# A change to a kernel

A Trainium2 kernel in Tile. Each change is traced through the code before it is run; then its result is given, and at the end why.

## The inputs

From the reference program:

~~~python
D_MODEL = 1024
BATCH = 1
SEQ = 512
DEPTH = 2
GRID_W = 64
CTX_LEN = 256
CONV_W = 512
CONV_K = 31
CONV_GROUPS = 8
RWKV_W = D_MODEL - CONV_W
HEAD = 64
N_HEADS = RWKV_W // HEAD
DECAY_RANK = 64
ICLR_RANK = 64
GATE_RANK = 160
SHIFT_K = 3
CONV_IN = 2 * CONV_W
RWKV_IN = 3 * RWKV_W + DECAY_RANK + ICLR_RANK + GATE_RANK
IN_COLS = CONV_IN + RWKV_IN
D_FF = -(-8 * D_MODEL // (3 * 256)) * 256
RMS_EPS = 1e-6
LN_EPS = 1e-5
GN_EPS = 64e-5
DECAY_SCALE = 0.606531
kernel_name = "hybrid_conformer_rwkv7_dit"
_drawn_inputs = setup_inputs
def setup_inputs(seed: int = 0) -> dict:
    key = jax.random.key(seed)
    ks = iter(jax.random.split(key, 40))
    def nrm(shape, scale):
        return jax.random.normal(next(ks), shape, jnp.float32) * scale
    L = DEPTH
    shift_base = jnp.array([0.25, 1.0, 0.25], jnp.float32)[None, :, None]
    return {
        "x": nrm((BATCH, SEQ, D_MODEL), 1.0),
        "c": nrm((BATCH, D_MODEL), 1.0),
        "ctx": nrm((BATCH, CTX_LEN, D_MODEL), 1.0),
        "c_ctx": nrm((D_MODEL,), 1.0),
        "ada_w": nrm((L, D_MODEL, 6 * D_MODEL), 0.5 * D_MODEL ** -0.5),
        "ada_b": nrm((L, 6 * D_MODEL), 0.02),
        "norm1_g": 1.0 + nrm((L, D_MODEL), 0.02),
        "norm2_g": 1.0 + nrm((L, D_MODEL), 0.02),
        "w_in": nrm((L, D_MODEL, IN_COLS), D_MODEL ** -0.5),
        "conv_w": nrm((L, CONV_K, CONV_W), CONV_K ** -0.5),
        "conv_b": nrm((L, CONV_W), 0.02),
        "cnorm_g": 1.0 + nrm((L, CONV_W), 0.02),
        "cnorm_b": nrm((L, CONV_W), 0.02),
        "shift_w": shift_base + nrm((L, SHIFT_K, RWKV_IN), 0.1),
        "decay_b0": jax.random.uniform(next(ks), (L, 2, RWKV_W), jnp.float32, -6.0, 0.0),
        "decay_up": nrm((L, 2, DECAY_RANK, RWKV_W), 0.5 * DECAY_RANK ** -0.5),
        "iclr_b0": nrm((L, 2, RWKV_W), 0.5),
        "iclr_up": nrm((L, 2, ICLR_RANK, RWKV_W), 0.5 * ICLR_RANK ** -0.5),
        "k_k": 0.85 + nrm((L, RWKV_W), 0.05),
        "k_a": 1.0 + nrm((L, RWKV_W), 0.05),
        "g_up": nrm((L, GATE_RANK, RWKV_W), GATE_RANK ** -0.5),
        "r_k": nrm((L, RWKV_W), 0.1),
        "gn_g": 1.0 + nrm((L, RWKV_W), 0.02),
        "gn_b": nrm((L, RWKV_W), 0.02),
        "w_out": nrm((L, D_MODEL, D_MODEL), D_MODEL ** -0.5),
        "ffn_wg": nrm((L, D_MODEL, D_FF), D_MODEL ** -0.5),
        "ffn_wu": nrm((L, D_MODEL, D_FF), D_MODEL ** -0.5),
        "ffn_wd": nrm((L, D_FF, D_MODEL), D_FF ** -0.5),
        "final_g": 1.0 + nrm((D_MODEL,), 0.02),
    }
def setup_inputs(seed=0):
    import zlib
    import numpy as np
    out = dict(_drawn_inputs(seed))
    spreads = {}
    factors = {'norm1_g': 5.126,
     'norm2_g': 18.586,
     'conv_b': 61.704,
     'cnorm_g': 200.0,
     'cnorm_b': 200.0,
     'decay_up': 6.745,
     'k_k': 83.153,
     'k_a': 14.927,
     'gn_g': 200.0,
     'gn_b': 200.0,
     'final_g': 7.297,
     'c_ctx': 4.996}
    for name, (base, spread) in spreads.items():
        noise = np.random.default_rng([zlib.crc32(name.encode()), seed]).standard_normal(out[name].shape)
        drawn = base * np.exp(spread * noise) if base else spread * noise
        out[name] = __import__('jax').numpy.asarray(drawn.astype(out[name].dtype))
    for name, factor in factors.items():
        out[name] = (out[name] * factor).astype(out[name].dtype)
    return out
~~~

## The kernel

This version passes the check below. Parts that the changes do not touch are left out, as marked.

~~~python
from contextlib import ExitStack
from itertools import chain as chain_
import numpy as np
import concourse.bass as bass
import concourse.tile as tile
from concourse import mybir
from concourse._compat import with_exitstack
F32 = mybir.dt.float32
F32R = mybir.dt.float32r
U8 = mybir.dt.uint8
AF = mybir.ActivationFunctionType
ALU = mybir.AluOpType
PSUM = bass.MemoryType.PSUM
D = 1024
SX, SC = 512, 256
T = SX + SC
DEPTH = 2
CONV_W, CONV_K = 512, 31
RW = 512
# ... lines 20 to 22 left out
C = 64
NCH = T // C
# ... lines 25 to 27 left out
PRM = {}
for _n, _w in (("ada_b", 48), ("n1", 8), ("n2", 8), ("conv_w", 4 * CONV_K), ("conv_b", 4), ("cn_g", 4),
               ("cn_b", 4), ("shift", 15 * 3), ("db", 8), ("ib", 8), ("k_k", 4), ("k_a", 4), ("r_k", 4),
               ("gn_g", 4), ("gn_b", 4)):
    PRM[_n] = (_o, _w)
    _o += _w
NPRM = _o
NCST = 128 * 4 + 2 + 256
O1 = 1024 + 3 * RW
WIN = [("wl", O1, 128)]
for _p in range(4):
    WIN += [(f"r{_p}", 1024 + 128 * _p, 128), (f"k{_p}", 1536 + 128 * _p, 128), (f"v{_p}", 2048 + 128 * _p, 128)]
# ... lines 40 to 45 stand in the diff
def _consts():
    ident = np.eye(128, dtype=np.float32)
    ones = np.full((128, 128), 1.0 / D, np.float32)
    blk = np.kron(np.eye(2), np.ones((64, 64))).astype(np.float32)
    cen = (np.eye(128) - blk / 64).astype(np.float32)
    sel = np.zeros((128, 2), np.float32)
    for j in range(4):
        sel[32 * j, 0] = sel[32 * j + 1, 1] = 1.0
    i, t = np.arange(64)[:, None], np.arange(64)[None, :]
    mb = np.concatenate([-1.0 * (i < t), 1.0 * (i <= t)], 1).astype(np.float32)
    mk = np.concatenate([i < t, i <= t], 1).astype(np.float32)
    gm = np.stack([np.concatenate([mk, mb], 0), np.concatenate([mb, mk], 0)], 1)
    gm = gm.reshape(128, 256)
    lm = []
    for s in LEVELS:
        low = ((i // (2 * s) == t // (2 * s)) & ((i // s) % 2 == 1) & ((t // s) % 2 == 0)).astype(np.float32)
        lm += [np.tile(low, (2, 1)), np.tile(low.T, (2, 1))]
    return np.ascontiguousarray(np.concatenate([ident, ones, blk, cen, sel, gm] + lm, 1))
def _cols(v):
    return v.reshape(-1, 128).T
def _pack(i):
    x = {}
    a = {k: np.asarray(v) for k, v in i.items()}
    x["xT"] = np.concatenate([a["x"][0], a["ctx"][0]], 0).T.reshape(8, 128, T)
    prm = np.zeros((128, DEPTH, NPRM), np.float32)
    for l in range(DEPTH):
# ... lines 72 to 76 left out
        put("n1", _cols(a["norm1_g"][l]))
        put("n2", _cols(a["norm2_g"][l]))
        put("conv_w", a["conv_w"][l].reshape(CONV_K, 4, 128).transpose(2, 1, 0).reshape(128, -1))
# ... lines 80 to 83 left out
        for n in range(13):
            sh[:, n, :] = a["shift_w"][l][:, 128 * n:128 * n + 128].T
        for n in range(2):
            sh[:80, 13 + n, :] = a["shift_w"][l][:, 1664 + 80 * n:1744 + 80 * n].T
        put("shift", sh.reshape(128, 45))
        put("db", _cols(a["decay_b0"][l].reshape(-1)))
        put("ib", _cols(a["iclr_b0"][l].reshape(-1)))
        for n, s in (("k_k", "k_k"), ("k_a", "k_a"), ("r_k", "r_k"), ("gn_g", "gn_g"), ("gn_b", "gn_b")):
            put(n, _cols(a[s][l]))
    x["prm"] = prm.reshape(128, -1)
    x["cvec"] = np.stack([_cols(a["c"][0]), _cols(a["c_ctx"]), _cols(a["final_g"])], 2).reshape(128, 24)
    x["ada"] = a["ada_w"].reshape(DEPTH, 8, 128, 48, 128).transpose(0, 3, 2, 1, 4).reshape(DEPTH, 48, 128, 1024)
    w = a["w_in"].reshape(DEPTH, 8, 128, -1)
    x["win"] = np.concatenate(
        [w[..., c:c + n].transpose(0, 2, 1, 3).reshape(DEPTH, 128, 8 * n) for _, c, n in WIN], 2)
    lr = np.zeros((DEPTH, 4, 128, 2, 2, 128), np.float32)
    lr[:, :, 0:64, :, 0] = a["decay_up"].reshape(DEPTH, 2, 64, 4, 128).transpose(0, 3, 2, 1, 4)
# ... lines 101 to 107 stand in the diff
    f0, parts = 0, []
    for nf in FPARTS:
        parts.append(wd[:, f0:f0 + nf].transpose(0, 2, 3, 1, 4).reshape(DEPTH, 128, 8 * nf * 128))
        f0 += nf
    x["wd"] = np.concatenate(parts, 2)
# ... lines 113 to 126 stand in the diff
@with_exitstack
def net(ctx: ExitStack, tc: tile.TileContext, I, out):
    nc = tc.nc
    V, A, PE, G = nc.vector, nc.scalar, nc.tensor, nc.gpsimd
    cp = ctx.enter_context(tc.tile_pool(name="cp", bufs=1))
    lp = ctx.enter_context(tc.tile_pool(name="lp", bufs=1))
    hp = ctx.enter_context(tc.tile_pool(name="hp", bufs=16))
    wp = ctx.enter_context(tc.tile_pool(name="wp", bufs=WRAW))
    wh_p = ctx.enter_context(tc.tile_pool(name="wh", bufs=WRAW))
    pd = ctx.enter_context(tc.tile_pool(name="pd", bufs=3, space=PSUM))
    pw = ctx.enter_context(tc.tile_pool(name="pw", bufs=3, space=PSUM))
    pc_ = ctx.enter_context(tc.tile_pool(name="pc", bufs=2, space=PSUM))
    dr = ctx.enter_context(tc.tile_pool(name="dr", bufs=1, space=bass.MemoryType.DRAM))
    uid = [0]
    def nm(s):
        uid[0] += 1
        return f"{s}_{uid[0]}"
    tps = [None, None]
    def open_tmp(bufs):
        tps[0] = ExitStack()
        tps[1] = tps[0].enter_context(tc.tile_pool(name=nm("tp"), bufs=bufs))
    def tmp_(s="t"):
        return tps[1].tile([128, T], F32, tag="t", name=nm(s))
    xp = [None, None]
    def open_x(l):
        xp[0] = ExitStack()
        xp[1] = xp[0].enter_context(tc.tile_pool(name=f"x{l}", bufs=9))
    def close_x():
        xp[0].close()
    def xtile():
        return xp[1].tile([128, T], F32, tag="x", name=nm("x"))
    def bank(tag="w"):
        pool = {"d": pd, "w": pw, "c": pc_}[tag]
        return pool.tile([128, 512], F32, tag=tag, name=nm("p" + tag))
    def act(out, in_, func=AF.Copy, **k):
        A.activation(out=out, in_=in_, func=func, **k)
    def stt(out, in0, scalar, in1, op0, op1, **k):
        V.scalar_tensor_tensor(out=out, in0=in0, scalar=scalar, in1=in1, op0=op0, op1=op1, **k)
    def tt(out, a, b, op):
        V.tensor_tensor(out=out, in0=a, in1=b, op=op)
    def ts(out, a, s1, s2_, op0=ALU.mult, op1=ALU.add):
        V.tensor_scalar(out=out, in0=a, scalar1=s1, scalar2=s2_, op0=op0, op1=op1)
    def mm(out, lhsT, rhs, start=True, stop=True):
        PE.matmul(out=out, lhsT=lhsT, rhs=rhs, start=start, stop=stop)
    def soon():
        return tc.high_priority(60)
    def run(steps):
        for _ in steps:
# ... lines 175 to 193 stand in the diff
    one65 = cp.tile([128, 4, 65], F32, name="one65")
    V.memset(one65, 1.0)
    V.memset(one65[:, :, 0:1], 0.0)
    xs = []
# ... lines 198 to 204 stand in the diff
    cth = cp.tile([128, 8, 2], F32, name="cth")
    act(cth, cvec[:, :, 0:2], AF.Tanh, scale=0.5)
    stt(cth, cth, 1.0, cvec[:, :, 0:2], ADD, MUL)
    ts(cs[:, :, 0:2], cth, 0.5, 0.0)
    def ada_load(l, g, pool, bufs):
# ... lines 210 to 235 stand in the diff
        return [(0, SX)] + ([(SX, T)] if ncol == T else [])
    def banks(ncol, tag="d"):
        return [(bank(tag), a, b) for a, b in segs(ncol)]
    def dense(ps, w, m, acts):
        hi, lo = w
        nk = len(acts)
        for k, (ah, al) in enumerate(acts):
            for n, (wt, at) in enumerate(((hi, ah), (hi, al), (lo, ah))):
                for pt, a, b in ps:
                    mm(pt[:m, 0:b - a], wt[:, m * k:m * k + m], at.bitcast(F32R)[:, a:b],
                       k == 0 and n == 0, k == nk - 1 and n == 2)
            yield
    def hilo(src, ncol, pool=None):
        if pool is None:
            h, l = (hp.tile([128, T], F32, tag="h", name=nm("h")) for _ in range(2))
        else:
            h, l = (pool.tile([128, T], F32, tag="m", name=nm("mid")) for _ in range(2))
        act(h.bitcast(F32R)[:, :ncol], src[:, :ncol])
        tt(l.bitcast(F32R)[:, :ncol], src[:, :ncol], h[:, :ncol], SUB)
        return h, l
    def colsum(lhsT, src, ncol, tag="d"):
        ps = banks(ncol, tag)
        for pt, a, b in ps:
            mm(pt[:, 0:b - a], lhsT, src[:, a:b])
        return ps
    def rsqrt(dst, ps, bias):
        for pt, a, b in ps:
            act(dst[:, a:b], pt[:, 0:b - a], AF.Ln, bias=bias)
        n = ps[-1][2]
        act(dst[:, :n], dst[:, :n], AF.Exp, scale=-0.5)
    def rms(ncol):
        acc = tmp_("acc")
        act(acc[:, :ncol], xs[0][:, :ncol], AF.Square)
        for k in range(1, 8):
# ... lines 270 to 281 stand in the diff
            tt(t[:, :ncol], xs[k][:, :ncol], r[:, :ncol], MUL)
            for i, (c0, c1) in enumerate(segs(ncol)):
                act(t[:, c0:c1], t[:, c0:c1], AF.Identity, scale=s[:, k, i:i + 1], bias=b[:, k, i:i + 1])
            res.append(hilo(t, ncol))
        return res
    def shifted(ps, n, m, l, t):
        o = l * NPRM + PRM["shift"][0] + 3 * n
        w = [prm[:m, o + j:o + j + 1] for j in range(3)]
        for pt, a, b in ps:
            act(t[:m, a:b], pt[:m, 0:b - a], AF.Copy, scale=w[1])
            stt(t[:m, a + 1:b], pt[:m, 0:b - a - 1], w[0], t[:m, a + 1:b], MUL, ADD)
            stt(t[:m, a:b - 1], pt[:m, 1:b - a], w[2], t[:m, a:b - 1], MUL, ADD)
        return t
    def gn(src, ncol, e, g, b):
        pc = colsum(cen, src, ncol, "w")
        y = tmp_("gy")
        for pt, c0, c1 in pc:
            act(y[:, c0:c1], pt[:, 0:c1 - c0])
        sq = tmp_("gsq")
        act(sq[:, :ncol], y[:, :ncol], AF.Square, scale=0.125)
        yield
        pv = colsum(blk, sq, ncol, "w")
        rsqrt(sq, pv, e)
        tt(y[:, :ncol], y[:, :ncol], sq[:, :ncol], MUL)
        ts(y[:, :ncol], y[:, :ncol], g, b)
        return sq, y
# ... lines 308 to 327 stand in the diff
        def load():
            if len(raws) < len(todo):
                l, _, g = todo[len(raws)]
# ... lines 331 to 351 stand in the diff
        def pcol(n, j=0):
            o = l * NPRM + PRM[n][0] + j
            return prm[:, o:o + 1]
        der = lp.tile([128, 36], F32, tag="der", name=nm("der"))
        o = l * NPRM
        ts(der[:, 0:16], prm[:, o + PRM["db"][0]:o + PRM["db"][0] + 16], 0.5, 0.0)
        ts(der[:, 16:20], prm[:, o + PRM["k_a"][0]:o + PRM["k_a"][0] + 4], 0.5, 0.0)
        ts(der[:, 20:24], prm[:, o + PRM["k_a"][0]:o + PRM["k_a"][0] + 4], -0.5, 1.0)
# ... lines 360 to 370 stand in the diff
        xs = None
        close_x()
        tps[0].close()
        open_tmp(2)
        mctx = ExitStack()
        s2 = mctx.enter_context(tc.tile_pool(name=f"s2_{l}", bufs=2))
        s1 = mctx.enter_context(tc.tile_pool(name=f"s1_{l}", bufs=1))
# ... lines 378 to 395 stand in the diff
            ps = banks(ncol)
            col = n0
            for pt, a, b in ps:
                for k in range(8):
                    for n in range(npass(name)):
                        mm(pt[:m, 0:b - a], w[n // 2][:, m * k:m * k + m], h[k][n % 2].bitcast(F32R)[:, a:b],
                           k == 0 and n == 0, k == 7 and n == npass(name) - 1)
                        col += b - a
                        if col >= PCOL:
# ... lines 405 to 410 stand in the diff
                act(t[0:64, :ncol], t[0:64, :ncol], AF.Tanh)
                u["wl"] = t
# ... lines 413 to 419 stand in the diff
            elif name[:2] == "cg":
                t = mt("z", 2)
                for pt, a, b in ps:
                    act(t[:, a:b], pt[:, 0:b - a], AF.Tanh, scale=0.5)
                u[name] = t
            else:
                z = u.pop(f"cg{p}")
                for pt, a, b in ps:
                    stt(z[:, a:b], z[:, a:b], 1.0, pt[:, 0:b - a], ADD, MUL)
                u[f"z{p}"] = z
        def conv(p):
            z = u.pop(f"z{p}")
            acc = mt("acc", 1)
            act(acc[:, :NE], z[:, :NE], AF.Identity,
                scale=cw[:, CONV_K * p + 15:CONV_K * p + 16], bias=pcol("conv_b", p))
            for j in range(CONV_K):
# ... lines 436 to 438 left out
                for a, b in segs(NE):
                    lo, hi = max(a, a - d), min(b, b - d)
                    stt(acc[:, lo:hi], z[:, lo + d:hi + d], cw[:, CONV_K * p + j:CONV_K * p + j + 1],
                        acc[:, lo:hi], MUL, ADD)
                if j == CONV_K - 1:
                    u[f"a{p}"] = acc
                yield
        def conv_out(p):
            acc = u.pop(f"a{p}")
# ... lines 448 to 454 stand in the diff
            k = u[f"k{p}"]
            lr = s1.tile([128, 2, 2, 128], F32, tag="lr", name=nm("lr"), bufs=LRB)
            nc.sync.dma_start(out=lr.rearrange("p d j c -> p (d j c)"), in_=I["lr"][l, p])
            kk = mt("kk", 1)
            act(kk[:, :T], k[:, :T], AF.Square, scale=pcol("k_k", p))
            yield
            ps = colsum(blk, kk, T, "w")
            for pt, a, b in ps:
                V.tensor_scalar(out=kk[:, a:b], in0=pt[:, 0:b - a], scalar1=1e-24, scalar2=None, op0=ALU.max)
            act(kk[:, :T], kk[:, :T], AF.Ln)
            act(kk[:, :T], kk[:, :T], AF.Exp, scale=-0.5)
            stt(kk[:, :T], k[:, :T], pcol("k_k", p), kk[:, :T], MUL, MUL)
            PS[p] = dict(k=k, kk=kk, lr=lr, y=None, seen=set(), S=None)
            yield
# ... lines 469 to 472 left out
        def dcols(ap, d, gi):
            if d == 0:
                c0 = C * nat(0, gi, 0)
                return ap[:, c0:c0 + 256].rearrange("p (c t) -> p c t", t=64)
            c0 = C * nat(1, gi, 3)
            return ap[:, c0:c0 + 256][:, ::-1].rearrange("p (c t) -> p c t", t=64)
        BS = {}
        def prep(b):
# ... lines 481 to 483 left out
            wl = u["wl"]
# ... lines 485 to 488 left out
            for d in range(2):
                pz = bank()
                lo = C * (nat(0, gi, 0) if d == 0 else nat(1, gi, 3))
# ... lines 492 to 521 left out
        def bonus(p):
# ... lines 523 to 526 left out
            ps = colsum(blk, bo, NE, "w")
# ... lines 528 to 551 left out
        def tokens(b, hf):
            p, gi = divmod(b, 3)
            P, B = PS[p], BS[b]
            bk = B["bk"]
            tT = s2.tile([128, 2, 4, 64], F32, tag="tT", name=nm("tT"), bufs=4)
            UV = s2.tile([128, 4, 2, 64], F32, tag="UV", name=nm("UV"), bufs=4)
            B["tT"].append(tT)
            B["UV"].append(UV)
            pt = [bank(), bank()]
            for s in range(2):
                for d in range(2):
                    cc = 2 * hf + s
                    o = 64 * (2 * s + d)
                    for hh in range(2):
                        hs = slice(64 * hh, 64 * hh + 64)
                        PE.transpose(pt[hh][:, o:o + 64],
                                     bk[hs, d, cc, hh:hh + 2, :].rearrange("p j t -> p (j t)"), ident[hs, hs])
            for hh in range(2):
                act(tT[:, hh, :, :], pt[hh][:, 0:256].rearrange("p (q j) -> p q j", j=64))
            yield
            pv = bank()
            for s in range(2):
                for d in range(2):
                    cc = 2 * hf + s
                    c0 = C * nat(0, gi, cc)
                    src = B["vr"][:, cc, :] if d else u[f"v{p}"][:, c0:c0 + 64]
                    o = 64 * (2 * s + d)
                    for hh in range(2):
                        hs = slice(64 * hh, 64 * hh + 64)
                        mm(pv[hs, o:o + 64], src[hs], ident[hs, hs])
            for hh in range(2):
                hs = slice(64 * hh, 64 * hh + 64)
                act(UV[hs, :, hh, :], pv[hs, 0:256].rearrange("p (q j) -> p q j", j=64))
            yield
# ... lines 586 to 619 left out
        def levels(b, hf):
            B = BS[b]
            Gt, Tm = B["G"][hf], B["T"][hf]
            for n, sz in enumerate(LEVELS):
                lm = lmask[:, n, :].rearrange("p (x t) -> p x t", x=2)
# ... lines 625 to 649 left out
        def chain(b, s):
# ... lines 651 to 681 left out
            if not fin:
# ... lines 683 to 687 left out
                with soon():
                    for d in range(2):
# ... lines 690 to 692 left out
                        else:
                            stt(Sn[:, d, :], pd_, pc[:, d, s:s + 1], Q[:, d, :], MUL, ADD)
                P["S"] = Sn
            yield
            if emit:
                if P["y"] is None:
                    P["y"] = mt("y", 1)
                py = bank("c")
                for d, hh in DH:
                    hs = slice(64 * hh, 64 * hh + 64)
                    q = 2 * s_ + d
                    if S is not None:
                        mm(py[hs, 64 * d:64 * d + 64], S[hs, d, :], KR[hs, d, s, 1, :], True, False)
                    mm(py[hs, 64 * d:64 * d + 64], UV[:, q, hh, :], Gt[:, hh, q, 64:128], S is None, True)
                for d in range(2):
                    n = nat(d, gi, s)
                    dst = P["y"][:, C * n:C * n + C]
                    if d:
                        dst = dst[:, ::-1]
                    if n in P["seen"]:
                        tt(dst, dst, py[:, 64 * d:64 * d + 64], ADD)
                    else:
                        act(dst, py[:, 64 * d:64 * d + 64])
                        P["seen"].add(n)
            yield
        def pair_out(p):
# ... lines 719 to 725 stand in the diff
        left = [0]
        def projection(names):
            w = win_load(names[0])
            for i, n in enumerate(names):
                nxt = None
                for _ in win(n, w, left[0]):
                    if nxt is None and i + 1 < len(names):
                        nxt = win_load(names[i + 1])
                    yield
                w = nxt
        def nsteps(names):
            return [-(-c // PCOL) for c in np.cumsum([8 * npass(n) * ncols(n) for n in names])]
        def weave(*lanes):
            order = sorted((first + (i + 1) * slots / n, j) for j, (first, slots, n, _) in enumerate(lanes) for i in range(n))
            for _, j in order:
                next(lanes[j][3], None)
        def z_part(b):
            yield from grams(b)
            base(b)
            yield
        def t_part(b, hf):
            inverses(b, hf)
            yield from levels(b, hf)
# ... lines 749 to 770 stand in the diff
                if gi == 0 and p:
                    lanes.append((0, 7, 2, pair_out(p - 1)))
                if co:
                    lanes.append((co[1], co[2], 3, conv_out(co[0])))
                for i, c0, cn, nt in cv:
                    if i not in taps:
                        taps[i] = conv(i)
                    lanes.append((c0, cn, nt, taps[i]))
                if b + 1 < 12:
                    lanes += [(0, 2, 2, tokens(b + 1, 1)), (12, 4, 4, t_part(b + 1, 0))]
                if gi == 0:
                    lanes.append((3, 12, 2, bonus(p)))
                if gi == 1 and p < 3:
# ... lines 784 to 837 stand in the diff
            for f in range(f0, f0 + nf):
                pp = []
                for j in range(2):
                    w = load_split(I["wgu"][l, f, j])
                    ps = banks(NE, "dw"[j])
                    run(dense(ps, w, 128, h))
                    pp.append(ps)
                t = tmp_("ft")
                for (pg, a, b), (pu, _, _) in zip(*pp):
                    act(t[:, a:b], pg[:, 0:b - a], AF.Tanh, scale=0.5)
                    stt(t[:, a:b], t[:, a:b], 1.0, pg[:, 0:b - a], ADD, MUL)
                    tt(t[:, a:b], t[:, a:b], pu[:, 0:b - a], MUL)
                mid.append(hilo(t, NE, mp))
            fend = f0 + nf == NF
            for n in range(8):
                w = load_split(I["wd"][l, :, woff:woff + 128 * nf], 128 * nf)
                woff += 128 * nf
                ps = banks(NE, "dw"[n % 2])
                run(dense(ps, w, 128, mid))
                xn = xs[n]
                if fend and not last:
                    xn = xtile()
                for i, (pt, a, b) in enumerate(ps):
                    if fend and not last and i == 0:
# ... lines 862 to 889 left out
~~~

## The check

Each version is built for the chip and then run in the instruction-level simulator with its race detector on. The run must end, and the outputs must be finite and agree with the reference within bounds. A version can fail by a data race, a semaphore race, a deadlock, NaN or inf, wrong values, a read of memory that it has not written, or a refusal by the build. The simulator fills memory that was never written with NaN and refuses most reads of bytes that still belong to an earlier tile. Tile gives a tile its slot at its first write; tiles of one tag take their slots in the order in which the code first writes them, while other ready work may be reordered; a deadlock over slots is found when the kernel is built. The race detector takes semaphore waits and drains, with what follows from them, as order. Queue order serves between TensorE's matmuls and transposes, except in the row-tile case below; on another engine it does not order a compute instruction's write after an earlier compute instruction's read, whatever the distance. It also counts as data races, when nothing orders them, two engines on one PSUM bank and 32-partition quadrant, reads included; two matmuls from different row tiles of one tiling mode into one bank and quadrant; and two Pool instructions in which different Q7 cores both read or both write the same 16 partitions, the cores being counted from each operand's start partition. A wait on an engine's compute instruction covers its earlier compute instructions. Most reads of SBUF or PSUM bytes last written under another tensor's name are refused, padding included.

## Change 1, to the kernel above

~~~diff
--- before.py
+++ after.py
@@ -40,6 +40,7 @@
     if _p:
         WIN += [(f"cg{_p - 1}", 512 + 128 * (_p - 1), 128), (f"cv{_p - 1}", 128 * (_p - 1), 128)]
 WIN += [("cg3", 896, 128), ("cv3", 384, 128), ("g0", O1 + 128, 80), ("g1", O1 + 208, 80)]
+EARLY, LATE = [0, 1, 2, 4, 5, 6], [3, 7]
 LEVELS = (16, 32)
 BL = 16 * 64 + 16
 BW = 16 * 128 + 16
@@ -101,7 +102,9 @@
     lr[:, :, 64:128, :, 1] = a["iclr_up"].reshape(DEPTH, 2, 64, 4, 128).transpose(0, 3, 2, 1, 4)
     x["lr"] = lr.reshape(DEPTH, 4, 128, 512)
     x["gup"] = a["g_up"].reshape(DEPTH, 2, 80, RW).transpose(0, 2, 1, 3).reshape(DEPTH, 80, 1024)
-    x["wout"] = a["w_out"].reshape(DEPTH, 8, 128, 8, 128).transpose(0, 3, 2, 1, 4).reshape(DEPTH, 8, 128, 1024)
+    wo = a["w_out"].reshape(DEPTH, 8, 128, 8, 128).transpose(0, 3, 2, 1, 4)
+    x["wo1"] = wo[:, :, :, EARLY].reshape(DEPTH, 8, 128, 768)
+    x["wo2"] = wo[:, :, :, LATE].reshape(DEPTH, 2, 4, 128, 256).transpose(0, 1, 3, 2, 4).reshape(DEPTH, 2, 128, 1024)
     gu = np.stack([a["ffn_wg"], a["ffn_wu"]], 1).reshape(DEPTH, 2, 8, 128, NF, 128)
     x["wgu"] = gu.transpose(0, 4, 1, 3, 2, 5).reshape(DEPTH, NF, 2, 128, 1024)
     wd = a["ffn_wd"].reshape(DEPTH, NF, 128, 8, 128)
@@ -113,14 +116,17 @@
     x["cst"] = _consts()
     return {k: np.ascontiguousarray(v) for k, v in x.items()}
 NT = 3
-FILL0 = ("k0", "wl", "r0", "v0", "cg0", "cv0", "r1", "k1", "v1")
-FILL1 = ("cg1", "r2", "k2", "v2", "cv1", "r3", "k3", "v3", "cg2", "cv2", "cg3", "cv3", "g0", "g1")
-FILL = (((.09, .096), ((0, 0, 16, 15),), None, 4, 2), ((.09, .096), ((0, 0, 16, 15),), None, 4, 2),
-        ((.09, .096), (), (0, 2, 9), 4, 2), ((.09, .096), (), None, 4, 2),
-        ((.09, .096), ((1, 6, 10, 8),), None, 4, 2), ((.09, .096), ((1, 0, 16, 10),), None, 4, 2),
-        ((.09, .096), ((1, 0, 16, 12),), None, 4, 2), ((.09, .096), (), (1, 2, 9), 4, 2),
-        ((.07, .058), ((2, 0, 16, 15),), None, 4, 4), ((.07, .058), ((2, 0, 16, 15),), None, 4, 4),
-        ((.07, .058), ((3, 9, 7, 9),), (2, 0, 9), 4, 4), ((.07, .058), ((3, 0, 9, 21),), (3, 10, 6), 4, 4))
+FIRST = ("k0", "wl", "r0")
+FILL0 = (("v0", "r1", "k1", "v1", "cg0", "cv0"), ("v0", "r1", "k1", "v1", "cg0", "cv0", "cg1"))
+FILL1 = (("cg1", "r2", "k2", "v2", "cv1", "r3", "k3", "v3", "cg2", "cv2", "cg3", "cv3", "g0", "g1"),
+         ("r2", "k2", "v2", "cv1", "r3", "k3", "v3", "cg2", "cv2", "cg3", "cv3", "g0", "g1"))
+FILL = ((.1, ((0, 0, 16, 15),), None, 4, 2), (.1, ((0, 0, 16, 15),), None, 4, 2),
+        (.1, (), (0, 2, 9), 4, 2), (.1, (), None, 4, 2),
+        (.1, ((1, 0, 16, 10),), None, 4, 2), (.1, ((1, 0, 16, 10),), None, 4, 2),
+        (.1, ((1, 0, 16, 10),), None, 4, 2), (.1, ((2, 12, 4, 4),), (1, 2, 9), 4, 2),
+        (.1, ((2, 0, 16, 14),), None, 4, 4), (.1, ((2, 0, 10, 12),), (2, 11, 5), 4, 4),
+        (.0, ((3, 0, 16, 15),), None, 4, 4), (.0, ((3, 0, 8, 15),), (3, 9, 7), 4, 4))
+OUTQ = (.19, .4)
 WRAW = 2
 PCOL = 2048
 LRB = 1
@@ -175,19 +181,15 @@
             pass
     MUL, ADD, SUB = ALU.mult, ALU.add, ALU.subtract
     open_tmp(NT)
+    cvec = cp.tile([128, 8, 3], F32, name="cvec")
+    nc.sync.dma_start(out=cvec.rearrange("p a b -> p (a b)"), in_=I["cvec"])
     cst = cp.tile([128, NCST], F32, name="cst")
-    nc.sync.dma_start(out=cst, in_=I["cst"][:, 0:NCST])
+    nc.sync.dma_start(out=cst[:, 0:514], in_=I["cst"][:, 0:514])
+    prm = cp.tile([128, DEPTH * NPRM], F32, name="prm")
+    nc.sync.dma_start(out=prm, in_=I["prm"])
     ident, onesm, blk, cen = (cst[:, 128 * j:128 * j + 128] for j in range(4))
     sel = cst[:, 512:514]
     gmask = cst[:, 514:770].rearrange("p (h u j) -> p h u j", h=2, u=1)
-    lmask = cp.tile([128, 2, 128], U8, name="lmask")
-    lm = tmp_("lm")
-    nc.sync.dma_start(out=lm[:, 0:256], in_=I["cst"][:, NCST:NCST + 256])
-    V.tensor_copy(out=lmask.rearrange("p a b -> p (a b)"), in_=lm[:, 0:256])
-    prm = cp.tile([128, DEPTH * NPRM], F32, name="prm")
-    nc.sync.dma_start(out=prm, in_=I["prm"])
-    cvec = cp.tile([128, 8, 3], F32, name="cvec")
-    nc.sync.dma_start(out=cvec.rearrange("p a b -> p (a b)"), in_=I["cvec"])
     eps = cp.tile([128, 3], F32, name="eps")
     for j, e in enumerate((1e-6, 1e-5, 64e-5)):
         V.memset(eps[:, j:j + 1], e)
@@ -198,7 +200,7 @@
     open_x("in")
     for k in range(8):
         t = xtile()
-        nc.scalar.dma_start(out=t, in_=I["xT"][k])
+        nc.sync.dma_start(out=t, in_=I["xT"][k])
         xs.append(t)
     cs = cp.tile([128, 8, 32], F32, name="cs")
     V.memset(cs, 0.0)
@@ -210,26 +212,28 @@
         raw = pool.tile([128, 1024], F32, tag="a", name=nm("ada"), bufs=bufs)
         nc.sync.dma_start(out=raw, in_=I["ada"][l, g])
         return raw
-    def ada_group(l, g, mod, c0, pool, raw, nxt):
+    def ada_sums(raw, pool):
         ps = bank("d")
         for k in range(8):
             q = k % 4
             mm(ps[32 * q:32 * q + 32, 0:128], cs[:, k, :], raw[:, 128 * k:128 * k + 128], k < 4, k >= 4)
-        ev = pool.tile([128, 128], F32, tag="ev", name=nm("ev"), bufs=1)
+        ev = pool.tile([128, 128], F32, tag="ev", name=nm("ev"), bufs=2)
         act(ev, ps[:, 0:128])
-        nxt()
-        yield
+        return ev
+    def ada_cols(l, g, mod, sc, c0, ev):
         pt = bank("d")
         mm(pt[:, 0:2], ev, sel)
         o = l * NPRM + PRM["ada_b"][0] + g
         ts(mod[:, g - c0, :], pt[:, 0:2], prm[:, o:o + 1], 0.0, ADD, ADD)
-        yield
-    def load_split(ap, n=1024):
+        if sc is not None and g - c0 >= 8:
+            o = l * NPRM + PRM["n1" if c0 == 0 else "n2"][0] + g - c0 - 8
+            ts(sc[:, g - c0 - 8, :], mod[:, g - c0, :], 1.0, prm[:, o:o + 1], ADD, MUL)
+    def load_split(ap, n=1024, pool=None):
         raw = wp.tile([128, 1024], F32, tag="w", name=nm("raw"))
         nc.sync.dma_start(out=raw[:, :n], in_=ap)
-        hi = wh_p.tile([128, 1024], F32R, tag="wh", name=nm("wh"))
+        hi = (pool or wh_p).tile([128, 1024], F32R, tag="wh", name=nm("wh"))
         act(hi[:, :n], raw[:, :n])
-        lo = wh_p.tile([128, 1024], F32R, tag="wl", name=nm("wl"))
+        lo = (pool or wh_p).tile([128, 1024], F32R, tag="wl", name=nm("wl"))
         tt(lo[:, :n], raw[:, :n], hi[:, :n].bitcast(F32), SUB)
         return hi, lo
     def segs(ncol):
@@ -270,12 +274,11 @@
             sq = tmp_("sq")
             act(sq[:, :ncol], xs[k][:, :ncol], AF.Square)
             tt(acc[:, :ncol], acc[:, :ncol], sq[:, :ncol], ADD)
-        ps = colsum(onesm, acc, ncol)
+        ps = colsum(onesm, acc, ncol, "c")
         r = tmp_("rstd")
         rsqrt(r, ps, eps[:, 0:1])
         return r
-    def modulated(ncol, s, b):
-        r = rms(ncol)
+    def modulated(ncol, s, b, r):
         res = []
         for k in range(8):
             t = tmp_("nt")
@@ -308,20 +311,17 @@
     mods = {}
     def ada_start(l, part):
         n, c0 = (16 if part % 2 == 0 else 8), (0, 16, 24, 40)[part]
-        mods[l, part] = lp.tile([128, n, 2], F32, tag=f"mod{part}", name=nm("mod"), bufs=2), c0
-        return range(c0, c0 + n)
+        mod = lp.tile([128, n, 2], F32, tag=f"mod{part}", name=nm("mod"), bufs=2)
+        sc = None
+        if part % 2 == 0:
+            sc = lp.tile([128, 8, 2], F32, tag=f"sc{part}", name=nm("sc"), bufs=2)
+        mods[l, part] = mod, sc, c0
+        return [c0 + 8 * j + i for i in range(8) for j in range(n // 8)]
     def ada_end(l, part):
-        mod = mods[l, part][0]
-        if part % 2:
-            if part == 3:
-                ts(mod, mod, 0.5, 0.0)
-            mods[l, part] = mod
-            return
-        sc = lp.tile([128, 8, 2], F32, tag=f"sc{part}", name=nm("sc"), bufs=2)
-        o = l * NPRM + PRM["n1" if part == 0 else "n2"][0]
-        for i in range(2):
-            stt(sc[:, :, i], mod[:, 8:16, i], 1.0, prm[:, o:o + 8], ADD, MUL)
-        mods[l, part] = (mod, sc)
+        mod, sc, _ = mods[l, part]
+        if part == 3:
+            ts(mod, mod, 0.5, 0.0)
+        mods[l, part] = mod if part % 2 else (mod, sc)
     def ada_steps(parts, pool, bufs):
         todo = [(l, part, g) for l, part in parts for g in ada_start(l, part)]
         raws = []
@@ -331,21 +331,37 @@
                 raws.append(ada_load(l, g, pool, bufs))
         for _ in range(bufs):
             load()
+        last = None
         for i, (l, part, g) in enumerate(todo):
-            yield from ada_group(l, g, *mods[l, part], pool, raws[i], load)
+            ev = ada_sums(raws[i], pool)
+            load()
+            yield
+            if last:
+                ada_cols(*last)
+            last = l, g, *mods[l, part], ev
             if i + 1 == len(todo) or todo[i + 1][:2] != (l, part):
+                ada_cols(*last)
+                last = None
                 ada_end(l, part)
+            yield
     stash = dr.tile([8, 128, SX], F32, name="stash")
     gd = dr.tile([2, 80, T], F32, name="gd")
     md = dr.tile([8, 128, T], F32, name="md")
+    part = dr.tile([8, 128, T], F32, name="part")
+    lmask = cp.tile([128, 2, 128], U8, name="lmask")
     dimg = [dr.tile([16, 4 * BW], F32, name=f"dimg{j}") for j in range(3)]
-    zt = tmp_("zero")
-    V.memset(zt, 0.0)
-    for t in dimg:
-        fl_ = t.rearrange("q z -> (q z)").rearrange("(p z) -> p z", p=128)
-        for a in range(0, BW // 2, T):
-            b = min(BW // 2, a + T)
-            nc.sync.dma_start(out=fl_[:, a:b], in_=zt[:, 0:b - a])
+    def late_constants():
+        nc.sync.dma_start(out=cst[:, 514:NCST], in_=I["cst"][:, 514:NCST])
+        lm = tmp_("lm")
+        nc.sync.dma_start(out=lm[:, 0:256], in_=I["cst"][:, NCST:NCST + 256])
+        V.tensor_copy(out=lmask.rearrange("p a b -> p (a b)"), in_=lm[:, 0:256])
+        zt = tmp_("zero")
+        V.memset(zt, 0.0)
+        for t in dimg:
+            fl_ = t.rearrange("q z -> (q z)").rearrange("(p z) -> p z", p=128)
+            for a in range(0, BW // 2, T):
+                b = min(BW // 2, a + T)
+                nc.sync.dma_start(out=fl_[:, a:b], in_=zt[:, 0:b - a])
     for l in range(DEPTH):
         last = l == DEPTH - 1
         NE = SX if last else T
@@ -360,11 +376,35 @@
         ts(der[:, 24:32], prm[:, o + PRM["cn_g"][0]:o + PRM["cn_g"][0] + 8], 0.5, 0.0)
         cw = lp.tile([128, 4 * CONV_K], F32, tag="cw", name=nm("cw"))
         ts(cw, prm[:, o + PRM["conv_w"][0]:o + PRM["conv_w"][0] + 4 * CONV_K], 0.5, 0.0)
+        win_off = {}
+        off = 0
+        for name, c0, m in WIN:
+            win_off[name] = (off, m)
+            off += 8 * m
+        def ncols(name):
+            return T if name[0] in "wkv" else NE
+        first = ExitStack()
+        fp = first.enter_context(tc.tile_pool(name=f"first{l}", bufs=len(FIRST)))
+        def win_load(name, pool=None):
+            off, m = win_off[name]
+            return load_split(I["win"][l, :, off:off + 8 * m], 8 * m, pool)
+        r = rms(T)
+        wf = [win_load(n, fp) for n in FIRST]
         if l == 0:
-            with tc.tile_pool(name="ada0", bufs=6) as pool:
-                run(ada_steps([(0, 0)], pool, 6))
+            ada0 = first.enter_context(tc.tile_pool(name="ada0", bufs=6))
+            run(ada_steps([(0, 0)], ada0, 6))
         mod1, sc1 = mods[l, 0]
-        h = modulated(T, sc1, mod1[:, 0:8, :])
+        h = modulated(T, sc1, mod1[:, 0:8, :], r)
+        if l == 0:
+            late_constants()
+        pf = [banks(ncols(n), t) for n, t in zip(FIRST, "dwc")]
+        for k in range(8):
+            for n in range(3):
+                for w, ps in zip(wf, pf):
+                    for pt, a, b in ps:
+                        mm(pt[:, 0:b - a], w[n // 2][:, 128 * k:128 * k + 128], h[k][n % 2].bitcast(F32R)[:, a:b],
+                           k == 0 and n == 0, k == 7 and n == 2)
+        first.close()
         if l:
             for k in range(8):
                 nc.scalar.dma_start(out=stash[k], in_=xs[k][:, :SX])
@@ -378,18 +418,8 @@
         def mt(tag, bufs):
             return s1.tile([128, T], F32, tag=tag, name=nm(tag), bufs=bufs)
         u = {}
-        win_off = {}
-        off = 0
-        for name, c0, m in WIN:
-            win_off[name] = (off, m)
-            off += 8 * m
-        def win_load(name):
-            off, m = win_off[name]
-            return load_split(I["win"][l, :, off:off + 8 * m], 8 * m)
-        def ncols(name):
-            return T if name[0] in "wkv" else NE
         def npass(name):
-            return 3 if name in FILL0 else 4
+            return 3 if name in FILL0[l] else 4
         def win(name, w, n0):
             m = win_off[name][1]
             ncol = ncols(name)
@@ -405,6 +435,10 @@
                             col -= PCOL
                             yield
             left[0] = col
+            finish(name, ps)
+        def finish(name, ps):
+            m = win_off[name][1]
+            ncol = ncols(name)
             p = int(name[-1]) if name != "wl" else 0
             if name == "wl":
                 t = shifted(ps, 12, m, l, mt("wl", 1))
@@ -413,7 +447,7 @@
             elif name[0] in "rkv":
                 u[name] = shifted(ps, "rkv".index(name[0]) * 4 + p, m, l, mt(name[0], 2))
             elif name[0] == "g":
-                t = shifted(ps, 13 + p, m, l, tmp_("g"))
+                t = shifted(ps, 13 + p, m, l, spare(p))
                 act(t[:m, :ncol], t[:m, :ncol], AF.Tanh, scale=0.5)
                 ts(t[:m, :ncol], t[:m, :ncol], 0.5, 0.5)
                 nc.sync.dma_start(out=gd[p, :, :ncol], in_=t[:m, :ncol])
@@ -448,7 +482,10 @@
             t, y = yield from gn(acc, NE, eps[:, 1:2], der[:, 24 + p:25 + p], der[:, 28 + p:29 + p])
             act(t[:, :NE], y[:, :NE], AF.Tanh)
             stt(y[:, :NE], t[:, :NE], 1.0, y[:, :NE], ADD, MUL)
-            nc.sync.dma_start(out=md[p, :, :NE], in_=y[:, :NE])
+            if p < 3:
+                nc.sync.dma_start(out=md[p, :, :NE], in_=y[:, :NE])
+            else:
+                late.append(hilo(y, NE))
             yield
         PS = {}
         def pair_prep(p):
@@ -719,7 +756,71 @@
             P = PS.pop(p)
             _, yn = yield from gn(P["y"], NE, eps[:, 2:3], pcol("gn_g", p), pcol("gn_b", p))
             tt(yn[:, :NE], yn[:, :NE], P["bo"][:, :NE], ADD)
-            nc.sync.dma_start(out=md[4 + p, :, :NE], in_=yn[:, :NE])
+            if p < 3:
+                nc.sync.dma_start(out=md[4 + p, :, :NE], in_=yn[:, :NE])
+            else:
+                tt(yn[:, :NE], yn[:, :NE], gate3[0][:, :NE], MUL)
+                late.append(hilo(yn, NE))
+            yield
+        early, late, gate3 = [], [], []
+        def spare(i):
+            return mt("rk"[i % 2], 2)
+        def mix_early():
+            gs, gu = [], []
+            for j in range(2):
+                t = hp.tile([128, T], F32, tag="h", name=nm("gs"))
+                nc.sync.dma_start(out=t[:80, :NE], in_=gd[j, :, :NE])
+                gs.append(t)
+                t = hp.tile([128, T], F32, tag="h", name=nm("gu"))
+                nc.sync.dma_start(out=t[:80, 0:RW], in_=I["gup"][l, :, RW * j:RW * j + RW])
+                gu.append(t)
+            def load(i):
+                t = spare(i)
+                nc.sync.dma_start(out=t[:, :NE], in_=md[EARLY[i], :, :NE])
+                return t
+            def gate(p):
+                ps = banks(NE, "w")
+                for pt, a, b in ps:
+                    for j in range(2):
+                        mm(pt[:, 0:b - a], gu[j][:80, 128 * p:128 * p + 128], gs[j][:80, a:b], j == 0, j == 1)
+                return ps
+            ld = [load(i) for i in range(4)]
+            yield
+            for i in range(6):
+                t = ld[i]
+                if i >= 3:
+                    for pt, a, b in gate(i - 3):
+                        tt(t[:, a:b], pt[:, 0:b - a], t[:, a:b], MUL)
+                early.append(hilo(t, NE))
+                if i + 4 < 6:
+                    ld.append(load(i + 4))
+                yield
+            t = mt("v", 2)
+            for pt, a, b in gate(3):
+                act(t[:, a:b], pt[:, 0:b - a])
+            gate3.append(t)
+            yield
+        def out_early():
+            w = load_split(I["wo1"][l, 0], 768)
+            col = 0
+            for n in range(8):
+                res = spare(n)
+                nc.sync.dma_start(out=res[:, :NE], in_=I["xT"][n] if l == 0 else stash[n])
+                nxt = load_split(I["wo1"][l, n + 1], 768) if n < 7 else None
+                ps = banks(NE)
+                for pt, a, b in ps:
+                    for k in range(6):
+                        for j in range(3):
+                            mm(pt[:, 0:b - a], w[j // 2][:, 128 * k:128 * k + 128],
+                               early[k][j % 2].bitcast(F32R)[:, a:b], k == 0 and j == 0, k == 5 and j == 2)
+                            col += b - a
+                            if col >= PCOL:
+                                col -= PCOL
+                                yield
+                for i, (pt, a, b) in enumerate(ps):
+                    stt(res[:, a:b], pt[:, 0:b - a], mods[l, 1][:, n, i:i + 1], res[:, a:b], MUL, ADD)
+                nc.sync.dma_start(out=part[n, :, :NE], in_=res[:, :NE])
+                w = nxt
             yield
         ada = ada_steps([(l, 1), (l, 2), (l, 3)] + ([] if last else [(1, 0)]), s1, 1)
         taps = {}
@@ -749,22 +850,23 @@
         def chains(b):
             for s in range(4):
                 yield from chain(b, s)
-        proj = projection(FILL0 + FILL1)
+        proj = projection(FILL0[l] + FILL1[l])
         with tc.manual_schedule(engines={mybir.EngineType.PE}):
-            e = nsteps(FILL0)
-            e0 = dict(zip(FILL0, e))
+            for name, ps in zip(FIRST, pf):
+                finish(name, ps)
+            e = nsteps(FILL0[l])
             B8 = 24 * T / PCOL
-            at = lambda name, d, n, steps, w: (e0[name] + d * B8, w * B8, n, steps)
-            weave(at("k0", .1, 2, pair_prep(0), 1.0), at("r0", .1, 3, prep(0), 1.2),
-                  at("v0", .7, 3, z_part(0), .6), at("cg0", .6, 2, tokens(0, 0), .4), at("cg0", 1.1, 2, tokens(0, 1), .4),
-                  at("cv0", .6, 3, prep(1), 1.2), at("r1", 1.2, 3, z_part(1), .6), at("k1", .9, 2, tokens(1, 0), .3),
-                  at("k1", .5, 4, t_part(0, 0), .5), (0, e[-1], e[-1], proj))
-            total = 8 * sum(npass(n) * ncols(n) for n in FILL1) / PCOL
+            at = lambda d, w, n, steps: (e[0] + d * B8, w * B8, n, steps)
+            weave(at(-.9, .5, 2, pair_prep(0)), at(-.5, .9, 3, prep(0)), at(.9, .6, 3, z_part(0)),
+                  at(1.6, .4, 2, tokens(0, 0)), at(2.0, .4, 2, tokens(0, 1)), at(2.4, 1.0, 3, prep(1)),
+                  at(3.6, .6, 3, z_part(1)), at(3.9, .5, 4, t_part(0, 0)), at(4.3, .3, 2, tokens(1, 0)),
+                  (0, e[-1], e[-1], proj))
+            total = 8 * sum(npass(n) * ncols(n) for n in FILL1[l]) / PCOL
             share, done = 0.0, e[-1]
             for b in range(12):
                 p, gi = divmod(b, 3)
                 q, cv, co, *na = FILL[b]
-                share += q[l]
+                share += q
                 nproj = e[-1] + round(share * total) - done
                 done += nproj
                 lanes = [(0, 16, 16, chains(b)), (0, 4, 4, t_part(b, 1)), (0, 16, nproj, proj), (0, 16, 2 * na[l], ada)]
@@ -784,54 +886,38 @@
                     lanes.append((0, 2, 2, pair_prep(p + 1)))
                 if b + 2 < 12:
                     lanes += [(2, 4, 3, prep(b + 2)), (9, 4, 3, z_part(b + 2)), (13, 2, 2, tokens(b + 2, 0))]
+                if b == 9:
+                    oute, nout, odone = out_early(), 8 * 18 * NE // PCOL + 1, 0
+                if b == 10:
+                    lanes.append((0, 8, 8, mix_early()))
+                if b >= 10:
+                    n = round(OUTQ[b - 10] * nout)
+                    odone += n
+                    lanes.append((9, 7, n, oute) if b == 10 else (0, 16, n, oute))
                 weave(*lanes)
                 BS.pop(b)
-            run(pair_out(3))
-            run(proj)
             run(ada)
+            weave((0, 4, nout - odone, oute), (0, 4, 2, pair_out(3)))
         mctx.close()
         tps[0].close()
         open_tmp(NT)
         open_x(l)
-        mix = []
-        for k in range(4):
-            t = xtile()
-            nc.sync.dma_start(out=t[:, :NE], in_=md[k, :, :NE])
-            mix.append(t)
-        gs, gu = [], []
-        for j in range(2):
-            t = xtile()
-            nc.sync.dma_start(out=t[:80, :NE], in_=gd[j, :, :NE])
-            gs.append(t)
-            t = xtile()
-            nc.sync.dma_start(out=t[:80, 0:RW], in_=I["gup"][l, :, RW * j:RW * j + RW])
-            gu.append(t)
-        mh = [hilo(mix[k], NE) for k in range(4)]
-        for p in range(4):
-            t = xtile()
-            nc.sync.dma_start(out=t[:, :NE], in_=md[4 + p, :, :NE])
-            ps = banks(NE)
-            for pt, a, b in ps:
-                for j in range(2):
-                    mm(pt[:, 0:b - a], gu[j][:80, 128 * p:128 * p + 128], gs[j][:80, a:b], j == 0, j == 1)
-            for pt, a, b in ps:
-                tt(t[:, a:b], pt[:, 0:b - a], t[:, a:b], MUL)
-            mh.append(hilo(t, NE))
         xs = []
         for n in range(8):
             xn = xtile()
-            nc.scalar.dma_start(out=xn[:, :NE], in_=I["xT"][n] if l == 0 else stash[n])
+            nc.sync.dma_start(out=xn[:, :NE], in_=part[n, :, :NE])
             xs.append(xn)
         for n in range(8):
-            w = load_split(I["wout"][l, n])
+            if n % 4 == 0:
+                w = load_split(I["wo2"][l, n // 4])
             ps = banks(NE)
-            run(dense(ps, w, 128, mh))
+            run(dense(ps, [t[:, 256 * (n % 4):256 * (n % 4) + 256] for t in w], 128, late))
             for i, (pt, a, b) in enumerate(ps):
                 stt(xs[n][:, a:b], pt[:, 0:b - a], mods[l, 1][:, n, i:i + 1], xs[n][:, a:b], MUL, ADD)
         fctx = ExitStack()
         mp = fctx.enter_context(tc.tile_pool(name=f"mid_{l}", bufs=2 * max(FPARTS) + 4))
         mod2, sc2 = mods[l, 2]
-        h = modulated(NE, sc2, mod2[:, 0:8, :])
+        h = modulated(NE, sc2, mod2[:, 0:8, :], rms(NE))
         f0, woff = 0, 0
         for nf in FPARTS:
             mid = []
~~~

### Trace

1. Hunks in diff order.
 - Host: `EARLY`, `LATE` and the packing of `wo1`, `wo2`.
 - Fill tables: `FIRST`, per-layer `FILL0`/`FILL1`, new `FILL`, `OUTQ`.
 - Constants: DMA order; `cst` loaded in two parts; `xT` loads move to the sync queue.
 - `ada_group` becomes `ada_sums` and `ada_cols`; `ev` gets bufs=2; `load_split` takes a pool.
 - `rms` uses tag "c"; `modulated` takes `r`; `ada_start`/`ada_end`/`ada_steps` are rewritten; `part` is new DRAM; `late_constants` is new.
 - First projection: `win_load` and `ncols` move up; pool `fp`; banks `pf` on tags d, w, c.
 - `win` is split into `win` and `finish`; the g tiles come from `spare`.
 - `conv_out(3)` and `pair_out(3)` append to `late`; `mix_early` and `out_early` are new.
 - Schedule: new weave, lanes at b=9 to 11, and `run(proj)` removed. The tail reads `part` and `wo2`.

2. Packing. `wo` is (layer, n, p, k, c). `EARLY` selects six k, 768 columns; `LATE` two k, 256. `wo2` groups four n per 1024 columns, and the kernel slices `256 * (n % 4)`. `dense` then takes `m*k` for k=0,1. `late` must be [conv 3, pair 3]: `conv_out(3)` runs at b=11 and `pair_out(3)` after it. This matches `LATE = [3, 7]`.

3. First-projection PSUM. `pf` takes two banks each of d (3), w (3) and c (2). `rms` also holds two c banks, but its `rsqrt` reads precede. `ada_sums` and `ada_cols` use d banks, whose readers are emitted before `pf`. All three `finish` calls come before the weave, so the c banks free before `chain` asks for one. No cycle.

4. ada. `ada_cols` for group i is emitted one turn late; at a part's end the last is flushed before `ada_end`. The order for 16 groups is c0, c0+8, c0+1 and so on, covering all. The scale uses the same `n1`/`n2` column that the removed `stt` used. `ev` may have two live tiles, and bufs is 2. Closed.

5. Constants. The first DMA covers `ident`, `onesm`, `blk`, `cen`, `sel`, that is columns 0 to 513. `gmask` and `lmask` are written in `late_constants` at l=0, before any gram or level. The zeroing of `dimg` is there too. Closed.

6. Slots of tag "h" (16). `mix_early` takes 4 for gs and gu and 12 for `early`, in all 16. The old `h` tiles end with the last projection matmul at b=9. `late` takes 4 more after `gate(3)` has read gs and gu, in b=10, before `conv_out(3)` at b=11. No wait points at later work. Tags r and k: the last `prep` is `prep(11)`, emitted at b=9, so `ld[0..3]` find two slots each at b=10. Closed.

7. Conv lanes. Conv 0 has 15+15 taps, conv 1 10+10+10, conv 2 4+14+12, conv 3 15+15, each 30; the lines that skip a tap are left out, and the old table also gave 30 for conv 0. For conv 0 at b=0, l=0, the first tap sits at 16/15 = 1.07, and the first projection step at 16/17 = 0.94, which finishes cv0. Closed narrowly.

8. Does `run(proj)` carry work that the lanes do not? Count at l=0, where NE = T = 768.
 - `FILL0[0]` has 6 names of 3 passes: 8·3·768 = 18432 columns each, 9 steps of 2048. Total 54, so e[-1] = 54.
 - `FILL1[0]` has 14 names of 4 passes: 8·4·768 = 24576, 12 steps each. Total 168.
 - The first weave makes 54 `next` calls. Ten blocks with q = .1 make `round(share * total)` = 168, since ten additions give 0.9999999999999999. At b=10 and 11 q is .0, so `nproj` = 54 + 168 − 222 = 0.

 In all, 222 calls reach `proj`.

9. Where is the generator after call 222? `col` starts at 0. In a 4-pass name the 512-wide bank has 32 matmuls and yields every fourth, 8 times; the 256-wide bank has 32 and yields every eighth, 4 times. The twelfth yield stands directly after the last matmul, with `col` back at 0. A 3-pass name gives 6 + 3, again ending on its last matmul. So yield 222 is the one inside the last matmul of g1, before
 `left[0] = col`
 `finish(name, ps)`.
 Every earlier name is finished by the next name's first call. g1 has no next name, and needs call 223.

10. Does anything else call `proj`? The lane `(0, 16, nproj, proj)` is empty at b=10 and 11. The lines after the loop are `run(ada)` and a weave of `oute` and `pair_out(3)`. The removed line `run(proj)` was the caller. By contrast `nout = 8 * 18 * NE // PCOL + 1` counts its final segment: 54 + 1.

11. Layer 1: `FILL0[1]` is 24·(3·768 + 4·512) = 104448, 51 steps exactly; `FILL1[1]` is 32·(4·768 + 9·512) = 245760, 120 steps exactly. The same end on a yield, so `finish("g1")` is missed there too.

12. Consequence. `finish` for g1 holds the only write of that plane: `nc.sync.dma_start(out=gd[p, :, :ncol], in_=t[:m, :ncol])` with p=1. `finish("g0")` writes only `gd[0]`. At b=10 `mix_early` runs with j=1:
 `nc.sync.dma_start(out=t[:80, :NE], in_=gd[j, :, :NE])`.
 `gd` is one DRAM tile with bufs=1; plane 1 was never written. The DMA reads unwritten bytes (NaN in the simulator) into gs[1], and `gate` uses them as a matmul operand for all heads.

13. Remaining places. `md` at b=10: `conv_out(2)` occupies slots 11 to 16 of b=9 and `pair_out(2)` slots 0 to 7 of b=9, so planes 0, 1, 2, 4, 5, 6 are written. `part` is written by `out_early` for all n, its last step being in the closing weave. `stash` at l=1 is written before `out_early`. `gate3[0]` is set at b=10, before `pair_out(3)`. An SBUF total cannot be formed from the printed lines.

14. Weighing. The packing, banks, slot order and conv lanes closed. One fault remains, certain on every schedule and in both layers: the projection generator is left on its last yield, so g1's gate half is never stored and `mix_early` reads `gd[1]` unwritten. The forecast is a failure by a read of memory never written. The NaN that follows in the gate matmul is the same fault seen a step later.

Verdict before the run: it reads memory that it has not written, or goes out of bounds (chance of passing: 4 in 100).

### Result

The version produced NaN or inf.

~~~text
NonfiniteError: gd_123 has 61440 nan elements, 100%
~~~

## Trying a fix

Steps 9 to 12 found this fault. The message's 61440 elements are 80 · 768, one whole plane of `gd`: `gd[1]` at `NE` = 768, which `mix_early` loads while `finish("g1")` is still waiting for call 223 of `proj`.

~~~diff
--- before.py
+++ after.py
@@ -890,4 +890,5 @@
                     oute, nout, odone = out_early(), 8 * 18 * NE // PCOL + 1, 0
                 if b == 10:
+                    run(proj)
                     lanes.append((0, 8, 8, mix_early()))
                 if b >= 10:
~~~

`run(proj)` now precedes the b=10 weave, so `finish("g1")` stores plane 1 before `mix_early` loads it, in both layers. No matmul is added. The g1 tile takes a k slot whose earlier tile, k2, has finished, and `ld[1]`, `ld[3]` follow in order. The d banks of g1 are released before `oute` asks for more. The left-out lines remain the main risk, since a second fault could have been hidden. Chance of passing: 80 in 100.

The patched version passed the check.

The pass confirms that resuming `proj` at b=10, ahead of `mix_early`, cures the fault in both layers; the patched version was not run on a chip. It restores the removed call at an earlier place. Among the waits it adds are those for the stored plane and for the k slot that the g1 tile now takes ahead of the later `spare` tiles of that tag. The message prints no plane index, so `gd[1]` is read from the code. The forecast's "k2, has finished" rests partly on left-out lines. Nothing of the change is given up.

## Why change 1 failed

The deciding rule comes from the code: a generator's lines after its last yield run only on another `next`. Before the change `run(proj)` stood after the loop and `gd` was read only after that, so a count that ended exactly on a yield did no harm. By the code a chip would be harmed too: the gate would multiply in whatever that DRAM held (not run).

The trace in hindsight. The cause forecast was right; the report took the form of a NaN. Steps 8, 9, 10 and 12 decided it.

Step 14 added "The NaN that follows in the gate matmul is the same fault seen a step later"; the message names `gd_123` itself, so the DMA's source was already caught.

The recounts hold: 51 and 120 steps at layer 1, `nout` = 55, and 16 slots in step 6. The size in the message settles the layer, since a plane at layer 1 would give 80·512 = 40960. Step 7 left the tap-skipping lines unseen. Step 3's "two banks each" holds at layer 0 only: at layer 1 `ncols("r0")` is NE = 512, so r0 takes one c bank, and the step's conclusion stands. No second fault was named, and the patched version showed none.

To carry over. When a change drops a final drain such as `run(proj)` and relies on counted `next` calls, check whether the count divides exactly, so that the last yield falls before the closing work, and whether a later read needs that work.
